# A change to a kernel

A Trainium2 kernel in Tile for eight cores. Each change is traced through the code before it is run; then its result is given, and at the end why.

## The inputs

From the reference program:

~~~python
D_MODEL = 1024
BATCH = 1
SEQ = 1024
DEPTH = 1
GRID_W = 64
CTX_LEN = 256
D_MIX = D_MODEL
SSD_WIDTH = D_MIX // 2
SSD_HEADDIM = 64
SSD_HEADS = SSD_WIDTH // SSD_HEADDIM
SSD_GROUPS = 2
HEADS_PER_GROUP = SSD_HEADS // SSD_GROUPS
SSD_STATE = 128
SSD_CONV = 3
SSD_CHUNK = 128
XBC_WIDTH = SSD_WIDTH + 2 * SSD_GROUPS * SSD_STATE
FNET_WIDTH = D_MIX // 4
FNET_GROUPS = 4
FNET_GDIM = FNET_WIDTH // FNET_GROUPS
POOL_WINDOWS = (2, 4, 8, 16)
POOL_WIDTH = D_MIX // 4
POOL_GDIM = POOL_WIDTH // len(POOL_WINDOWS)
D_FF = 256 * ((8 * D_MODEL // 3 + 255) // 256)
FFN_CONV = 3
OFF_Z = 0
OFF_XBC = OFF_Z + SSD_WIDTH
OFF_DT = OFF_XBC + XBC_WIDTH
OFF_FNET = OFF_DT + 2 * SSD_HEADS
OFF_POOL = OFF_FNET + FNET_WIDTH
N_IN = OFF_POOL + POOL_WIDTH
ALPHA = (2.0 * DEPTH) ** 0.25
BETA = (8.0 * DEPTH) ** -0.25
EPS = 1e-6
kernel_name = "hybrid_ssd_fourier_pool_convffn_prefix"
~~~

The reference program's inputs, by name, type and shape, before any split over the cores:

~~~text
x: bfloat16 [1, 1024, 1024]
c: bfloat16 [1, 1024]
ctx: bfloat16 [1, 256, 1024]
c_ctx: bfloat16 [1024]
w_ada: bfloat16 [1, 1024, 6144]
b_ada: bfloat16 [1, 6144]
w_in: bfloat16 [1, 1024, 2064]
ssd_conv_w: bfloat16 [1, 3, 1024]
ssd_conv_b: bfloat16 [1, 1024]
ssd_dt_bias: bfloat16 [1, 2, 8]
ssd_a_log: bfloat16 [1, 2, 8]
ssd_d: bfloat16 [1, 8]
ssd_norm_w: bfloat16 [1, 512]
fnet_w: bfloat16 [1, 4, 64, 64]
pool_w: bfloat16 [1, 4, 64, 64]
pool_scale: bfloat16 [1, 256]
w_out: bfloat16 [1, 1024, 1024]
ln1_g: bfloat16 [1, 1024]
ln1_b: bfloat16 [1, 1024]
ffn_w_up: bfloat16 [1, 1024, 5632]
ffn_conv_w: bfloat16 [1, 3, 3, 5632]
ffn_conv_b: bfloat16 [1, 5632]
ffn_w_down: bfloat16 [1, 2816, 1024]
ln2_g: bfloat16 [1, 1024]
ln2_b: bfloat16 [1, 1024]
~~~

## The kernel

This version passes the check below. Parts that the changes do not touch are left out, as marked.

~~~python
import numpy as np
import ml_dtypes
import concourse.bass as bass
from concourse import mybir
from concourse.kernels.custom_comms import mesh
F32 = mybir.dt.float32
BF = mybir.dt.bfloat16
ACT = mybir.ActivationFunctionType
ALU = mybir.AluOpType
G8 = [list(range(8))]
ALPHA = 2.0 ** 0.25
EPS = 1e-6
def input_shard_spec():
    r = ("core_a", "core_b", "hbm")
    return {
        "x": (None, r, None),
        "ctx": (None, r, None),
        "ssd_dt_bias": (None, None, r),
        "ssd_a_log": (None, None, r),
        "ssd_d": (None, r),
        "fnet_w": (None, ("core_a", "core_b"), None, "hbm"),
        "pool_w": (None, ("core_a", "core_b"), None, "hbm"),
        "pool_scale": (None, r),
    }
def _tables():
    i = np.arange(128)
    t, s = i[:, None], i[None, :]
    ident = (t == s).astype(np.float64)
# ... lines 29 to 37 left out
    ec = np.zeros((128, 8, 2, 128))
# ... lines 39 to 49 left out
    band = np.zeros((8, 128, 5, 128))
# ... lines 51 to 67 left out
def kernel(tc, ins, outs):
    nc = tc.nc
    out = outs[0]
    A = {k: v[:] for k, v in ins.items()}
# ... lines 72 to 76 left out
    pid = nc.partition_id()
    pid4 = pid // 4
    pid2 = pid // 2
    act = nc.scalar.activation
    V = nc.vector
    PE = nc.tensor
    P = nc.gpsimd
    from contextlib import ExitStack
    with ExitStack() as es:
# ... lines 86 to 89 left out
        pac = es.enter_context(tc.psum_pool(name="pac", bufs=1))
        EN = mybir.EngineType
        es.enter_context(tc.manual_schedule(engines={EN.PE, EN.Activation, EN.DVE, EN.SP}))
        def T(name, shape, dt=BF, tag=None):
            return pool.tile(shape, dt, name=name, tag=tag or name)
        def MM(shape, dt=F32):
            return pmm.tile(shape, dt, name="mm", tag="mm")
        def SM(shape, dt=F32):
            return psm.tile(shape, dt, name="sm", tag="sm")
# ... lines 99 to 104 left out
        s2 = T("s2", [128, 128])
# ... lines 106 to 120 left out
        ident = cst[:, 0:128]
# ... lines 122 to 131 left out
        wxd = T("wxd", [128, 2, 8, 2])
        wc = T("wc", [128, 8, 192])
        gx = T("gx", [64, 56, 64])
        w16 = T("w16", [128, 8, 2, 8])
        wi = A["w_in"][0].rearrange("(k p) c -> p k c", p=128)
        sc4 = T("sc4", [128, 5])
        cw, cb = A["ssd_conv_w"][0], A["ssd_conv_b"]
        brow = T("brow", [1, 192])
        q.dma_start(out=winA[0][:], in_=wi[:, :, bass.ds(pid * 64 + 512, 64)])
        q.dma_start(out=winA[1][:], in_=wi[:, :, bass.ds(pid * 64, 64)])
        q.dma_start(out=winA[2][:], in_=wi[:, :, bass.ds(pid4 * 128 + 1024, 128)])
        q.dma_start(out=sc4[:, 0:2], in_=A["ssd_dt_bias"].rearrange("o d h -> o (d h)").to_broadcast([128, 2]))
        q.dma_start(out=sc4[:, 2:4], in_=A["ssd_a_log"].rearrange("o d h -> o (d h)").to_broadcast([128, 2]))
        q.dma_start(out=sc4[:, 4:5], in_=A["ssd_d"].to_broadcast([128, 1]))
        q.dma_start(out=s2[0:3, 0:64], in_=cw[:, bass.ds(pid * 64, 64)])
        q.dma_start(out=s2[3:6, :], in_=cw[:, bass.ds(pid4 * 128 + 512, 128)])
        q.dma_start(out=s2[6:9, :], in_=cw[:, bass.ds(pid4 * 128 + 768, 128)])
        q.dma_start(out=w16[:].rearrange("p k d h -> p k (d h)"), in_=wi[:, :, 1536:1552])
        q.dma_start(out=winB[0][:], in_=wi[:, :, bass.ds(pid4 * 128 + 1280, 128)])
        q.dma_start(out=winB[1][:], in_=wi[:, :, bass.ds(pid2 * 64 + 1552, 64)])
        q.dma_start(out=winB[2][:], in_=wi[:, :, bass.ds(pid2 * 64 + 1808, 64)])
        q.dma_start(out=cst[:, 128:1056], in_=cst_d[:, 128:1056])
        q.dma_start(out=s2[9:10, :], in_=cb[:, bass.ds(pid4 * 128 + 512, 128)])
        q.dma_start(out=s2[10:11, :], in_=cb[:, bass.ds(pid4 * 128 + 768, 128)])
        q.dma_start(out=s2[12:20, 64:128], in_=A["ssd_norm_w"][0].rearrange("(r p) -> r p", p=64))
        fw, fb = A["ffn_conv_w"][0], A["ffn_conv_b"]
        CW = (128, 128, 96)
        for h in range(2):
            q.dma_start(out=s2[20 + 3 * h:22 + 3 * h, :], in_=fb[:, bass.ds(pid * 352 + h * 2816, 256)].rearrange("o (k p) -> (o k) p", p=128))
            q.dma_start(out=s2[22 + 3 * h:23 + 3 * h, 0:96], in_=fb[:, bass.ds(pid * 352 + (h * 2816 + 256), 96)])
        q.dma_start(out=brow[:, 0:64], in_=cb[:, bass.ds(pid * 64, 64)])
        q.dma_start(out=brow[:, 64:192], in_=cb[:, bass.ds(pid4 * 128 + 512, 128)])
        fnw = T("fnw", [64, 32])
        plw = T("plw", [128, 32])
        pls = T("pls", [128, 32])
        q.dma_start(out=fnw[:], in_=A["fnet_w"][0, 0])
        c64 = T("c64", [64, 8, 2, 64])
        ec = T("ec", [128, 8, 2, 128])
        band = T("band", [128, 5, 128])
        q.dma_start(out=c64[:].rearrange("p a b c -> p (a b c)"), in_=c64_d[:, :])
        q.dma_start(out=wada[:, :, 256:768], in_=wa[:, :, bass.ds(pid * 512 + 2048, 512)])
        wout = T("wout", [128, 8, 1024])
        wo = A["w_out"][0]
        q.dma_start(out=wout[64:128], in_=wo[0:512].rearrange("(r p) c -> p r c", p=64))
        q.dma_start(out=plw[64:128, :], in_=A["pool_w"][0, 0])
        q.dma_start(out=pls[64:128, :], in_=A["pool_scale"].to_broadcast([64, 32]))
        r3 = T("r3", [66, 3, 32])
# ... lines 179 to 187 left out
        lnb = T("lnb", [128, 2, 1024])
        lnc = T("lnc", [128, 2, 1024])
# ... lines 190 to 195 left out
        for i, nm in enumerate(("ln2_g", "ln2_b")):
            q.dma_start(out=lnc[:, i], in_=A[nm].to_broadcast([128, 1024]))
        def rpow(mv, e):
            p = mv.shape[0]
            P.tensor_scalar(mv[:, 3:4], mv[:, 1:2], e, None, ALU.add)
            return P.tensor_tensor(mv[:, 3:4], mv[:, 3:4], nh[0:p, 0:1], ALU.pow).ins
        def aggr(name, st, p, e):
            mv = wk.tile([p, 4], F32, name=name + "mv", tag="lnmv")
            V.bn_aggr(mv[:, 0:2], st[:].rearrange("p a b -> p (a b)"))
            return mv, rpow(mv, e)
        def bstat(name, p):
            return wk.tile([p, 2, 6], F32, name=name + "st", tag="lnst")
        AG = "R p f -> S p R f"
        fl = lambda a: a.rearrange("p k t -> p (k t)")
        def gather(parts, stream):
            with tc.collective(replica_groups=G8, shared_outs=[o for o, _, _ in parts], sems=len(parts), stream=stream) as cc:
                incs = [cc.remote_dma_broadcast_einops(o, i, remote_sem=cc.sems[n], repeat=pat) for n, (o, i, pat) in enumerate(parts)]
                for n, (o, i, pat) in enumerate(parts):
                    cc.wait_inc(cc.sems[n], incs[n], acquire=[o])
        def warm(n):
            t_ = MM([128, 512])
            for _ in range(n):
                PE.matmul(t_[:], lhsT=ident, rhs=xn[:, 0:512], start=True, stop=True)
# ... lines 219 to 225 left out
        ux = T("ux", [128, 1026])
        uB = T("uB", [128, 1026])
        uC = T("uC", [128, 1026])
# ... lines 229 to 261 left out
        px = SM([128, 8, 128], BF)
# ... lines 263 to 275 left out
        warm(8)
        def hx(h, k):
            return hTx[k // 4][:, 4 * h:4 * h + 4, k % 4, :]
        hcf = hcc[:].rearrange("p k r t -> p k (r t)")
# ... lines 280 to 282 left out
        WA = ((0, 64), (64, 128), (128, 256))
        WB = ((0, 128), (128, 192), (192, 256))
# ... lines 285 to 294 left out
        fp = T("fp", [128, 1024])
        def mmk(ps, i, h, ks):
            for k in ks:
                PE.matmul(ps[:], lhsT=(wxA, wxB)[i // 2][:, k, i % 2 * 128:i % 2 * 128 + 128], rhs=hx(h, k), start=k == 0, stop=k == 7)
        def pbias(ps, i):
            parts = ([(winA[0], 0, 64), (winA[1], 64, 128)], [(winA[2], 0, 128)], [(winB[0], 0, 128)], [(winB[1], 0, 64), (winB[2], 64, 128)])[i]
            for w_, a, b in parts:
                for k in range(8):
                    PE.matmul(ps[a:b], lhsT=w_[:, k], rhs=shb[:, k], start=k == 0, stop=k == 7)
        bu = T("bu", [128, 6, 2], F32)
        blocks = [(i, h, MM([128, 512])) for i in range(2) for h in range(2)]
        for i, h, ps in blocks:
            mmk(ps, i, h, range(4))
        pbA = SM([128, 2, 2])
        for i in range(2):
            pbias(pbA[:, i], i)
        V.tensor_copy(bu[:, 0:2], pbA[:])
        V.tensor_copy(wdt[:], w16[:, :, :, bass.ds(V.partition_id(), 1)].rearrange("p k d h -> p k (d h)"))
        for v in range(2):
            V.tensor_tensor(wxd[:, v], wdt[:], sc1[:, :, v:v + 1].to_broadcast([128, 8, 2]), ALU.mult)
        for k in range(8):
            for i, (a, b) in enumerate(WB):
                V.tensor_scalar(wxB[:, k, a:b], winB[i][:, k], sc1[:, k, 0:1], None, ALU.mult)
        for i, h, ps in blocks:
            mmk(ps, i, h, range(4, 8))
            if i == 0:
                V.tensor_scalar(ux[:, 1 + 512 * h:513 + 512 * h], ps[:], bu[:, 0, 0:1], None, ALU.add)
            else:
                act(uB[:, 1 + 512 * h:513 + 512 * h], ps[:], ACT.Identity, bias=bu[:, 1, 0:1])
        pdt = SM([128, 10, 2])
        for c in list(range(2, 10)) + [0, 1]:
            for k in range(8):
                l = hcf[:, k, 128 * c:128 * c + 128] if c < 2 else hTx[k // 4][:, c - 2, k % 4, :]
                r = wxd[:, 1 if c < 2 else 0, k]
                PE.matmul(pdt[:, c], lhsT=l, rhs=r, start=k == 0, stop=k == 7)
        pbB = SM([128, 4, 2])
        for v in range(2):
            for k in range(8):
                PE.matmul(pbB[:, 2 + v], lhsT=shb[:, k, v:v + 1].to_broadcast([128, 128]), rhs=wdt[:, k], start=k == 0, stop=k == 7)
        for i in range(2):
            pbias(pbB[:, i], 2 + i)
        V.tensor_copy(bu[:, 2:6], pbB[:])
        V.tensor_tensor(bu[:, 4:6], bu[:, 4:6], sc4[:, 0:2].unsqueeze(1).to_broadcast([128, 2, 2]), ALU.add)
        dv = T("dv", [128, 10, 2], F32)
        V.tensor_tensor(dv[:, 0:2], pdt[:, 0:2], bu[:, 5:6].to_broadcast([128, 2, 2]), ALU.add)
        V.tensor_tensor(dv[:, 2:10], pdt[:, 2:10], bu[:, 4:5].to_broadcast([128, 8, 2]), ALU.add)
        dtmp = T("dtmp", [128, 10, 2], F32)
        act(dtmp[:], dv[:], ACT.Abs)
        act(dtmp[:], dtmp[:], ACT.Exp, scale=-1.0)
        act(dtmp[:], dtmp[:], ACT.Ln, bias=1.0)
        dt = T("dt", [128, 2, 10], F32)
        V.scalar_tensor_tensor(dt[:].rearrange("p d c -> p c d"), dv[:], 0.0, dtmp[:], ALU.max, ALU.add)
        dA = T("dA", [128, 2, 10])
        V.scalar_tensor_tensor(dA[:], dt[:], -1.0, ea[:].unsqueeze(2).to_broadcast([128, 2, 10]), ALU.mult, ALU.mult)
        spk = T("spk", [128, 4, 2, 8, 128])
        U, E, ecs, W = (spk[:, i] for i in range(4))
        for d in range(2):
            V.tensor_tensor(U[:, d], (m_gt, m_lt)[d].unsqueeze(1).to_broadcast([128, 8, 128]),
                            dA[:, d, 2:10].unsqueeze(2).to_broadcast([128, 8, 128]), ALU.mult)
        for h in range(2):
            ps = MM([128, 512])
            mmk(ps, 2, h, range(8))
            V.tensor_scalar(uC[:, 1 + 512 * h:513 + 512 * h], ps[:], bu[:, 2, 0:1], None, ALU.add)
        pg = SM([64, 16, 32])
        for m in range(16):
            PE.matmul(pg[:, m], lhsT=c64[:, m // 2, m % 2], rhs=fnw[:], start=True, stop=True)
        act(gx[:, 0:8].rearrange("p a b -> p (a b)"), pg[:].rearrange("p a b -> p (a b)"), ACT.Copy)
        for i in range(1, 7):
            P.tensor_copy(gx[:, i * 8:i * 8 + 8], gx[:, 0:8])
        pa2 = SM([128, 4])
        for j in range(4):
            for k in range(8):
                PE.matmul(pa2[:, j:j + 1], lhsT=wada[:, k, 256 + j * 128:384 + j * 128], rhs=cs[:, 0, k:k + 1], start=k == 0, stop=k == 7)
        ms2 = T("ms2", [128, 4], F32)
        V.tensor_tensor(ms2[:], pa2[:], s1t[:, 2:6], ALU.add)
        ma2 = T("ma2", [128, 8, 4], F32)
        gather([(ma2[:], ms2[:], AG)], "ada")
# ... lines 372 to 385 left out
        V.tensor_copy(colb[:], ps2[:, 0:16])
        pd = SM([128, 4, 10])
        PE.matmul(pd[:, 0], lhsT=m_gt, rhs=dA[:, 0], start=True, stop=True)
        PE.matmul(pd[:, 1], lhsT=m_lt, rhs=dA[:, 1], start=True, stop=True)
        PE.matmul(pd[:, 2:4], lhsT=ones, rhs=dA[:], start=True, stop=True)
        dec = T("dec", [128, 4, 10], F32)
        act(dec[:], pd[:], ACT.Exp)
        wst = T("wst", [128, 2, 10])
        V.tensor_tensor(wst[:], dec[:, 0:2], dt[:], ALU.mult)
        dtb = T("dtb", [128, 2, 10])
        V.tensor_copy(dtb[:], dt[:])
        dg1 = T("dg1", [128, 9, 128])
        V.tensor_tensor(dg1[:], ident.unsqueeze(1).to_broadcast([128, 9, 128]), colb[:, 0:9].unsqueeze(2).to_broadcast([128, 9, 128]), ALU.mult)
        di = T("di", [128, 128])
        V.tensor_scalar(di[:], ident, sc4[:, 4:5], None, ALU.mult)
        def decay(d, h):
            vm = (v_le, v_ge)[d]
            ps = MM([128, 4, 128])
            PE.matmul(ps[:], lhsT=ident, rhs=(neg_f, neg_b)[d].unsqueeze(1).to_broadcast([128, 4, 128]), start=True, stop=False, skip_group_check=True)
            for c in range(4):
                PE.matmul(ps[:, c], lhsT=U[:, d, 4 * h + c], rhs=vm, start=False, stop=c == 3, skip_group_check=True)
            act(E[:, d, 4 * h:4 * h + 4], ps[:], ACT.Exp)
            pe = MM([128, 4, 128])
            for c in range(4):
                i = 2 + 4 * h + c
                PE.matmul(pe[:, c], lhsT=dA[:, d, i:i + 1].to_broadcast([128, 128]), rhs=vm, start=True, stop=True)
            act(ecs[:, d, 4 * h:4 * h + 4], pe[:], ACT.Exp)
        def proj_f(h):
            ps = MM([128, 512])
            mmk(ps, 3, h, range(8))
            V.tensor_scalar(fp[:, 512 * h:512 * h + 512], ps[:], bu[:, 3, 0:1], None, ALU.add)
# ... lines 417 to 426 left out
        gb = T("gb", [128, 2, 1024])
        def gates(i):
            for h in range(2):
                ps = SM([128, 4, 128])
                for b in range(4):
                    n = i * 8 + h * 4 + b
                    PE.matmul(ps[:, b], lhsT=gcol[:, n:n + 1].to_broadcast([128, 128]), rhs=ident, start=True, stop=True)
                act(gb[:, i, 512 * h:512 * h + 512].rearrange("p (a b) -> p a b", a=4), ps[:], ACT.Copy, scale=1.0 / ALPHA)
# ... lines 435 to 447 left out
        X = T("X", [128, 10, 64])
        Bt = T("Bt", [128, 10, 128])
        BT = T("BT", [128, 1024])
        CT = T("CT", [128, 1024])
        sz = T("sz", [128, 1024])
        Xw = T("Xw", [128, 10, 2, 64])
        def conv_tok(ps, src, off, kind, n, bo):
            for tp in range(3):
                PE.matmul(ps, lhsT=src[:, off + tp:off + tp + 128], rhs=dg1[0:src.shape[0], kind * 3 + tp, 0:n], start=tp == 0, stop=False)
            PE.matmul(ps, lhsT=ones[0:1, :], rhs=brow[:, bo:bo + n], start=False, stop=True)
        def conv_ch(dst, src, kind, bc, h):
            ps = MM([128, 512])
            for tp in range(3):
                PE.matmul(ps[:], lhsT=dg1[:, kind * 3 + tp], rhs=src[:, 512 * h + tp:512 * h + tp + 512], start=tp == 0, stop=tp == 2)
            act(dst[:, 512 * h:512 * h + 512], ps[:], ACT.Silu, bias=col[:, bc:bc + 1])
        ps = MM([128, 8, 64])
        for c in range(8):
            conv_tok(ps[:, c], ux[0:64], c * 128, 0, 64, 0)
        act(X[:, 2:10], ps[:], ACT.Silu)
        ps = MM([128, 2, 64])
        for c in range(2):
            conv_tok(ps[:, c], ucx[:], c * 128, 0, 64, 0)
        act(X[:, 0:2], ps[:], ACT.Silu)
        for h in range(2):
            conv_ch(BT, uB, 1, 9, h)
        ps = MM([128, 2, 128])
        for c in range(2):
            conv_tok(ps[:, c], ucB[:], c * 128, 1, 128, 64)
        act(Bt[:, 0:2], ps[:], ACT.Silu)
        for d in range(2):
            V.tensor_tensor(Xw[:, :, d], X[:], wst[:, d].unsqueeze(2).to_broadcast([128, 10, 64]), ALU.mult)
        pbt = SM([128, 8, 128], BF)
        for c in range(8):
            PE.transpose(pbt[:, c], BT[:, c * 128:c * 128 + 128], ident)
        V.tensor_copy(Bt[:, 2:6], pbt[:, 0:4])
        act(Bt[:, 6:10], pbt[:, 4:8], ACT.Copy)
        for h in range(2):
            conv_ch(CT, uC, 2, 10, h)
        Hs = T("Hs", [128, 2, 10, 64], F32)
        S = T("S", [128, 10, 2, 64], F32)
        for c0, n in ((0, 2), (2, 4), (6, 4)):
            ps = MM([128, n, 128])
            for c in range(n):
                PE.matmul(ps[:, c], lhsT=Bt[:, c0 + c], rhs=Xw[:, c0 + c].rearrange("p d e -> p (d e)"), start=True, stop=True)
            act(S[:, c0:c0 + n].rearrange("p c d e -> p c (d e)"), ps[:], ACT.Copy)
        act(sz[64:128], ux[64:128, 1:1025], ACT.Silu)
        order = ([0, 1, 2, 3, 4, 5, 6, 7, 8], [1, 0, 9, 8, 7, 6, 5, 4, 3])
        CE = T("CE", [128, 2, 8, 128])
        Hb = T("Hb", [128, 2, 8, 64])
        pgs = []
        for h in range(2):
            pgm = MM([128, 4, 128])
            for c in range(4):
                o = (4 * h + c) * 128
                PE.matmul(pgm[:, c], lhsT=BT[:, o:o + 128], rhs=CT[:, o:o + 128], start=True, stop=True)
            pgs.append(pgm)
        for d in range(2):
            V.tensor_copy(Hs[:, d, 0], S[:, order[d][0], d])
        for i in range(1, 9):
            for d in range(2):
                c = order[d][i]
                V.scalar_tensor_tensor(Hs[:, d, i], Hs[:, d, i - 1], dec[:, 2 + d, c:c + 1], S[:, c, d], ALU.mult, ALU.add)
            if i == 4:
                act(Hb[:, :, 0:4], Hs[:, :, 1:5], ACT.Copy)
            if i in (3, 5):
                h = i // 2 - 1
                V.tensor_tensor(W[:, 0, 4 * h:4 * h + 4], Ec[:, 4 * h:4 * h + 4], pgs[h][:], ALU.mult)
        act(Hb[:, 0, 4:8], Hs[:, 0, 5:9], ACT.Copy)
        V.tensor_copy(Hb[:, 1, 4:8], Hs[:, 1, 5:9])
        for d in range(2):
            P.tensor_tensor(CE[:, d].rearrange("p c l -> p (c l)"), CT[:], ecs[:, d].rearrange("p c l -> p (c l)"), ALU.mult)
        mixT = T("mixT", [128, 8, 128])
        yp = pac.tile([128, 8, 128], F32, name="acc", tag="acc")
        plx = T("plx", [128, 32])
        V.tensor_tensor(plx[64:128], plw[64:128], pls[64:128], ALU.mult)
        pq = MM([128, 512])
        for a in range(8):
            r = gx[:, 0:7 * a + 1:a, :] if a else gx[:, 0:1, :].to_broadcast([64, 8, 64])
            PE.matmul(pq[:], lhsT=fp[0:64, a * 128:a * 128 + 128], rhs=r, start=a == 0, stop=a == 7)
        Q = T("Q", [128, 8, 2, 32])
        pp = SM([128, 8, 32])
        for a in range(8):
            PE.matmul(pp[:, a], lhsT=fp[64:128, a * 128:a * 128 + 128], rhs=plx[64:128, :], start=True, stop=True)
        pk = T("pk", [128, 8, 32])
        act(pk[:], pp[:], ACT.Copy)
        act(Q[:].rearrange("p a b c -> p (a b c)"), pq[:], ACT.Copy)
        for h in range(2):
            po = MM([128, 4, 128])
            for b in range(4):
                a = 4 * h + b
                o = po[32:64, b]
                PE.matmul(o, lhsT=pk[:, a], rhs=band[:, 0 if a == 0 else 2 if a == 7 else 1], start=True, stop=False)
                if a > 0:
                    PE.matmul(o, lhsT=pk[:, a - 1], rhs=band[:, 3], start=False, stop=a == 7)
                if a < 7:
                    PE.matmul(o, lhsT=pk[:, a + 1], rhs=band[:, 4], start=False, stop=True)
            act(mixT[32:64, 4 * h:4 * h + 4], po[32:64], ACT.Copy)
        for h in range(2):
            pf = MM([32, 4, 128])
            for b in range(4):
                for ri in range(2):
                    PE.matmul(pf[:, b], lhsT=Q[:, 4 * h + b, ri], rhs=ec[:, 4 * h + b, ri], start=ri == 0, stop=ri == 1)
            act(mixT[0:32].rearrange("p s t -> p (s t)").rearrange("p (q b) -> p b q", b=8)[:, 4 * h:4 * h + 4], pf[:], ACT.Copy)
        for c in range(8):
            o = yp[64:128, c]
            PE.matmul(o, lhsT=X[:, 2 + c], rhs=di[:], start=c % 4 == 0, stop=False, skip_group_check=True)
            PE.matmul(o, lhsT=X[:, 2 + c], rhs=W[:, 0, c], start=False, stop=False, skip_group_check=True)
        for c in range(8):
            o = yp[64:128, c]
            PE.matmul(o, lhsT=Hb[:, 0, c], rhs=CE[:, 0, c], start=False, stop=False, skip_group_check=True)
            PE.matmul(o, lhsT=Hb[:, 1, 7 - c], rhs=CE[:, 1, c], start=False, stop=True, skip_group_check=True)
        for h in range(2):
            V.tensor_tensor(mixT[64:128, 4 * h:4 * h + 4], yp[64:128, 4 * h:4 * h + 4], sz[64:128, 512 * h:512 * h + 512].rearrange("p (c l) -> p c l", c=4), ALU.mult)
        rx = T("rx", [128, 8, 128])
        mesh.tile_mesh_alltoall_device(tc, rx[:], mixT[:], replica_groups=G8, stream="h")
        nc.scalar.preload_act_table_set("natural_log_exp_and_others")
        r3p = T("r3p", [66, 32, 3])
        P.tensor_copy(r3p[:], r3[:].rearrange("p d c -> p c d"))
        pb2 = SM([128, 6])
        for i in range(6):
            h, j = divmod(i, 3)
            for k in range(8):
                PE.matmul(pb2[0:CW[j], i:i + 1], lhsT=wup[:, k, h, j * 128:j * 128 + CW[j]], rhs=sh2[:, k:k + 1], start=k == 0, stop=k == 7)
        pw3 = SM([96, 66], BF)
        PE.transpose(pw3[:], r3p[:].rearrange("p c d -> p (c d)"), ident[0:66, 0:66])
        bup = T("bup", [128, 6], F32)
        for i in range(2):
# ... lines 575 to 579 left out
        wdn1 = [T("wdn1%d" % i, [128, 2, 1024], tag=("wxA", "wxB", "wc", "ec")[i]) for i in range(4)]
        def wdn(j, r):
            return wdn1[r // 2][0:CW[j], r % 2] if j == 1 else wdn02[j // 2][0:CW[j], r]
        q.dma_start(out=wdn02[0][:], in_=wd[0:128])
# ... lines 584 to 588 left out
        for g in range(2):
            V.tensor_tensor(sq[64:128, 4 * g:4 * g + 4], rx[64:128, 4 * g:4 * g + 4], rx[64:128, 4 * g:4 * g + 4], ALU.mult)
            for r in range(4):
                PE.matmul(pr[64:128, g], lhsT=ones[64:128, 0:64], rhs=sq[64:128, 4 * g + r], start=r == 0, stop=r == 3)
        act(lr[64:128], pr[64:128], ACT.Ln, scale=1.0 / 256, bias=epsc[64:128, 0:1])
        act(rr[64:128], lr[64:128], ACT.Exp, scale=-0.5)
        for g in range(2):
            V.tensor_tensor(rx[64:128, 4 * g:4 * g + 4], rx[64:128, 4 * g:4 * g + 4], rr[64:128, g:g + 1].to_broadcast([64, 4, 128]), ALU.mult)
        for t_ in (wdn02[1], wdn1[0], wdn1[1], wdn1[2], wdn1[3]):
            V.tensor_copy(t_[0:1, 0, 0:1], rr[64:65, 0, 0:1])
        for i in range(4):
            q.dma_start(out=wdn1[i][:], in_=wd[128:256, 2 * i:2 * i + 2])
        q.dma_start(out=wdn02[1][0:96], in_=wd[256:352])
        gates(1)
        nc.scalar.preload_act_table_set("gelu_apprx_tanh_and_others")
        z = pac.tile([128, 1024], F32, name="acc", tag="acc")
        st1 = bstat("l1", 128)
        for h in range(2):
            o = z[:, 512 * h:512 * h + 512]
            PE.matmul(o, lhsT=ident, rhs=xt[:, 512 * h:512 * h + 512], start=True, stop=False)
            for r in range(8):
                PE.matmul(o, lhsT=rx[:, r], rhs=wout[:, r, 512 * h:512 * h + 512], start=False, stop=r == 7)
        kst = T("kst", [96, 66, 32])
        P.tensor_tensor(kst[:], i3.unsqueeze(1).to_broadcast([96, 66, 32]), wcol[:].unsqueeze(2).to_broadcast([96, 66, 32]), ALU.mult)
        for k in range(8):
            V.tensor_scalar(wup[:, k].rearrange("p h c -> p (h c)"), wup[:, k].rearrange("p h c -> p (h c)"), sc2[:, k:k + 1], None, ALU.mult)
        for h in range(2):
            V.bn_stats(st1[:, h], z[:, 512 * h:512 * h + 512])
        m1, _ = aggr("l1", st1, 128, EP1)
        x1 = T("x1", [128, 1024])
        x1f = T("x1f", [128, 1024], tag="BT")
        st2 = T("st2", [128, 2, 6], F32)
        for h in range(2):
            sl = slice(512 * h, 512 * h + 512)
            V.scalar_tensor_tensor(x1f[:, sl], z[:, sl], m1[:, 0:1], lnb[:, 0, sl], ALU.subtract, ALU.mult)
        for h in range(2):
            sl = slice(512 * h, 512 * h + 512)
            V.scalar_tensor_tensor(x1[:, sl], x1f[:, sl], m1[:, 3:4], lnb[:, 1, sl], ALU.mult, ALU.add)
            V.bn_stats(st2[:, h], x1[:, sl])
        m2, _ = aggr("l2", st2, 128, EPS)
        xn2 = T("xn2", [128, 1024], tag="CT")
        px = SM([128, 8, 128], BF)
        h2s = T("h2s", [128, 8, 128], tag="hsx")
        warm(6)
        for h in range(2):
            V.tensor_scalar(xn2[:, 512 * h:512 * h + 512], x1[:, 512 * h:512 * h + 512], m2[:, 0:1], m2[:, 3:4], ALU.subtract, ALU.mult)
            for k in range(4 * h, 4 * h + 4):
                PE.transpose(px[:, k], xn2[:, k * 128:k * 128 + 128], ident)
        act(h2s[:, 0:4], px[:, 0:4], ACT.Copy)
        V.tensor_copy(h2s[:, 4:8], px[:, 4:8])
        h2x = [T("h2%d" % i, [128, 8, 4, 128], tag="hT%d" % i) for i in range(2)]
        gather([(h2x[i][:].rearrange("p r k t -> p r (k t)"), fl(h2s[:, 4 * i:4 * i + 4]), AG) for i in range(2)], "h")
        warm(10)
        ap_ = [T("ap%d" % i, [128, 18, 66], tag=("Hs", "S", "hcc", "CE", "Xw", "Bt")[i]) for i in range(6)]
        for a in ap_:
            P.memset(a[:, 0:1], 0.0)
            P.memset(a[:, 17:18], 0.0)
            P.memset(a[:, 1:17, 0:1], 0.0)
            P.memset(a[:, 1:17, 65:66], 0.0)
        hr = [T("hr%d" % j, [128, 8, 128], tag=("ux", "uB", "uC")[j]) for j in range(3)]
        gg = T("gg", [128, 1024], tag="sz")
        stk0 = T("stk0", [96, 4, 1056], tag="gx")
        stk12 = T("stk12", [96, 2, 4, 1056], tag="wout")
        stk = [stk0[:], stk12[:, 0], stk12[:, 1]]
        seq = [3, 0, 4, 1, 5, 2]
        def up(i, h, ks, ps):
            hf, j = divmod(i, 3)
            w_ = CW[j]
            for k in ks:
                PE.matmul(ps[0:w_], lhsT=wup[:, k, hf, j * 128:j * 128 + w_], rhs=h2x[k // 4][:, 4 * h:4 * h + 4, k % 4, :], start=k == 0, stop=k == 7)
        def up_out(n, h, ps):
            i = seq[n]
            w_ = CW[i % 3]
            act(ap_[i][0:w_, 1 + 8 * h:9 + 8 * h, 1:65], ps[0:w_].rearrange("p (a b) -> p a b", a=8), ACT.Identity, bias=bup[0:w_, i:i + 1])
        def stack(n):
            i = seq[n]
            nb = CW[i % 3] // 32
            src = ap_[i][:].rearrange("p a b -> p (a b)")
            for b in range(nb):
                w0 = src[32 * b:32 * b + 32, 0:1056]
                win3 = bass.AP(w0.tensor, w0.offset, [list(w0.ap[0]), [66, 3], [1, 1056]])
                q.dma_start(out=stk[n % 3][:, b, :], in_=win3)
        KI = lambda blk, dx: (blk // 11) * 33 + dx * 11 + blk % 11
        hid = [wk.tile([128, 8, 128], BF, name="hid", tag="hid") for j in range(3)]
        def conv(n):
            i = seq[n]
            hf, j = divmod(i, 3)
            nb = CW[j] // 32
            w_ = CW[j]
            for h in range(2):
# ... lines 679 to 686 left out
                if hf:
                    act(gg[0:w_, 512 * h:512 * h + 512], pv, ACT.Gelu_apprx_tanh, bias=bias)
                else:
                    V.scalar_tensor_tensor(hid[j][0:w_, 4 * h:4 * h + 4].rearrange("p a b -> p (a b)"), pv, bias, gg[0:w_, 512 * h:512 * h + 512], ALU.add, ALU.mult)
            if not hf:
                mesh.tile_mesh_alltoall_device(tc, hr[j][0:w_], hid[j][0:w_], replica_groups=G8, stream="h")
        def wdn_scale(j):
            for r in range(8):
                V.tensor_tensor(wdn(j, r), wdn(j, r), gb[0:CW[j], 1], ALU.mult)
        z2 = pac.tile([128, 1024], F32, name="acc", tag="acc")
        def down(j):
            w_ = CW[j]
            for h in range(2):
                o = z2[:, 512 * h:512 * h + 512]
                if j == 0:
                    PE.matmul(o, lhsT=ident, rhs=x1[:, 512 * h:512 * h + 512], start=True, stop=False)
                for r in range(8):
                    PE.matmul(o, lhsT=hr[j][0:w_, r], rhs=wdn(j, r)[:, 512 * h:512 * h + 512], start=False, stop=(j == 2 and r == 7))
        fb4 = [(n, h, MM([128, 512])) for n in range(2) for h in range(2)]
        for n, h, ps in fb4:
            up(seq[n], h, range(4), ps)
        for n, h, ps in fb4:
# ... lines 709 to 723 left out
        down(0)
        conv(5)
        down(1)
        down(2)
        st3 = bstat("l3", 128)
        for h in range(2):
            V.bn_stats(st3[:, h], z2[:, 512 * h:512 * h + 512])
        m3, _ = aggr("l3", st3, 128, EP1)
        y1 = T("y1", [128, 1024], tag="xn")
        yo = T("yo", [128, 1024], tag="cn")
        for p in range(2):
            sl = slice(512 * p, 512 * p + 512)
            V.scalar_tensor_tensor(y1[:, sl], z2[:, sl], m3[:, 0:1], lnc[:, 0, sl], ALU.subtract, ALU.mult)
        for p in range(4):
            sl = slice(256 * p, 256 * p + 256)
            V.scalar_tensor_tensor(yo[:, sl], y1[:, sl], m3[:, 3:4], lnc[:, 1, sl], ALU.mult, ALU.add)
        ya = [T("ya%d" % p, [128, 8, 512], tag="hT%d" % p) for p in range(2)]
        gather([(ya[p // 2][:, :, 256 * (p % 2):256 * (p % 2) + 256], yo[:, 256 * p:256 * p + 256], AG) for p in range(4)], "h")
        for p in range(4):
            q.dma_start(out=out[0].rearrange("(r p) d -> p r d", p=128)[:, :, 256 * p:256 * p + 256], in_=ya[p // 2][:, :, 256 * (p % 2):256 * (p % 2) + 256])
~~~

## The check

Each version is built for the chip and then run in the instruction-level simulator with its race detector on. The run must end, and the outputs must be finite and agree with the reference within bounds. A version can fail by a data race, a semaphore race, a deadlock, NaN or inf, wrong values, a read of memory that it has not written, or a refusal by the build. The simulator fills memory that was never written with NaN and refuses most reads of bytes that still belong to an earlier tile. Tile gives a tile its slot at its first write; tiles of one tag take their slots in the order in which the code first writes them, while other ready work may be reordered; a deadlock over slots is found when the kernel is built.

## Change 1, to the kernel above

~~~diff
--- before.py
+++ after.py
@@ -146,19 +146,19 @@
         q.dma_start(out=s2[0:3, 0:64], in_=cw[:, bass.ds(pid * 64, 64)])
         q.dma_start(out=s2[3:6, :], in_=cw[:, bass.ds(pid4 * 128 + 512, 128)])
         q.dma_start(out=s2[6:9, :], in_=cw[:, bass.ds(pid4 * 128 + 768, 128)])
+        q.dma_start(out=s2[9:10, :], in_=cb[:, bass.ds(pid4 * 128 + 512, 128)])
+        q.dma_start(out=s2[10:11, :], in_=cb[:, bass.ds(pid4 * 128 + 768, 128)])
+        q.dma_start(out=s2[12:20, 64:128], in_=A["ssd_norm_w"][0].rearrange("(r p) -> r p", p=64))
+        fw, fb = A["ffn_conv_w"][0], A["ffn_conv_b"]
+        CW = (128, 128, 96)
+        for h in range(2):
+            q.dma_start(out=s2[20 + 3 * h:22 + 3 * h, :], in_=fb[:, bass.ds(pid * 352 + h * 2816, 256)].rearrange("o (k p) -> (o k) p", p=128))
+            q.dma_start(out=s2[22 + 3 * h:23 + 3 * h, 0:96], in_=fb[:, bass.ds(pid * 352 + (h * 2816 + 256), 96)])
         q.dma_start(out=w16[:].rearrange("p k d h -> p k (d h)"), in_=wi[:, :, 1536:1552])
         q.dma_start(out=winB[0][:], in_=wi[:, :, bass.ds(pid4 * 128 + 1280, 128)])
         q.dma_start(out=winB[1][:], in_=wi[:, :, bass.ds(pid2 * 64 + 1552, 64)])
         q.dma_start(out=winB[2][:], in_=wi[:, :, bass.ds(pid2 * 64 + 1808, 64)])
         q.dma_start(out=cst[:, 128:1056], in_=cst_d[:, 128:1056])
-        q.dma_start(out=s2[9:10, :], in_=cb[:, bass.ds(pid4 * 128 + 512, 128)])
-        q.dma_start(out=s2[10:11, :], in_=cb[:, bass.ds(pid4 * 128 + 768, 128)])
-        q.dma_start(out=s2[12:20, 64:128], in_=A["ssd_norm_w"][0].rearrange("(r p) -> r p", p=64))
-        fw, fb = A["ffn_conv_w"][0], A["ffn_conv_b"]
-        CW = (128, 128, 96)
-        for h in range(2):
-            q.dma_start(out=s2[20 + 3 * h:22 + 3 * h, :], in_=fb[:, bass.ds(pid * 352 + h * 2816, 256)].rearrange("o (k p) -> (o k) p", p=128))
-            q.dma_start(out=s2[22 + 3 * h:23 + 3 * h, 0:96], in_=fb[:, bass.ds(pid * 352 + (h * 2816 + 256), 96)])
         q.dma_start(out=brow[:, 0:64], in_=cb[:, bass.ds(pid * 64, 64)])
         q.dma_start(out=brow[:, 64:192], in_=cb[:, bass.ds(pid4 * 128 + 512, 128)])
         fnw = T("fnw", [64, 32])
@@ -308,13 +308,13 @@
         pbA = SM([128, 2, 2])
         for i in range(2):
             pbias(pbA[:, i], i)
-        V.tensor_copy(bu[:, 0:2], pbA[:])
         V.tensor_copy(wdt[:], w16[:, :, :, bass.ds(V.partition_id(), 1)].rearrange("p k d h -> p k (d h)"))
         for v in range(2):
             V.tensor_tensor(wxd[:, v], wdt[:], sc1[:, :, v:v + 1].to_broadcast([128, 8, 2]), ALU.mult)
-        for k in range(8):
-            for i, (a, b) in enumerate(WB):
+        for i, (a, b) in enumerate(WB):
+            for k in range(8):
                 V.tensor_scalar(wxB[:, k, a:b], winB[i][:, k], sc1[:, k, 0:1], None, ALU.mult)
+        V.tensor_copy(bu[:, 0:2], pbA[:])
         for i, h, ps in blocks:
             mmk(ps, i, h, range(4, 8))
             if i == 0:
@@ -322,15 +322,23 @@
             else:
                 act(uB[:, 1 + 512 * h:513 + 512 * h], ps[:], ACT.Identity, bias=bu[:, 1, 0:1])
         pdt = SM([128, 10, 2])
-        for c in list(range(2, 10)) + [0, 1]:
+        pbB = SM([128, 4, 2])
+        psC = [MM([128, 512]) for h in range(2)]
+        def dtchunk(c):
             for k in range(8):
                 l = hcf[:, k, 128 * c:128 * c + 128] if c < 2 else hTx[k // 4][:, c - 2, k % 4, :]
-                r = wxd[:, 1 if c < 2 else 0, k]
-                PE.matmul(pdt[:, c], lhsT=l, rhs=r, start=k == 0, stop=k == 7)
-        pbB = SM([128, 4, 2])
+                PE.matmul(pdt[:, c], lhsT=l, rhs=wxd[:, 1 if c < 2 else 0, k], start=k == 0, stop=k == 7)
+        for k in range(8):
+            mmk(psC[0], 2, 0, [k])
+            dtchunk(2 + k)
+        dtchunk(0)
+        mmk(psC[1], 2, 1, [0, 1, 2])
+        dtchunk(1)
+        mmk(psC[1], 2, 1, [3, 4])
         for v in range(2):
             for k in range(8):
                 PE.matmul(pbB[:, 2 + v], lhsT=shb[:, k, v:v + 1].to_broadcast([128, 128]), rhs=wdt[:, k], start=k == 0, stop=k == 7)
+        mmk(psC[1], 2, 1, [5, 6, 7])
         for i in range(2):
             pbias(pbB[:, i], 2 + i)
         V.tensor_copy(bu[:, 2:6], pbB[:])
@@ -352,9 +360,7 @@
             V.tensor_tensor(U[:, d], (m_gt, m_lt)[d].unsqueeze(1).to_broadcast([128, 8, 128]),
                             dA[:, d, 2:10].unsqueeze(2).to_broadcast([128, 8, 128]), ALU.mult)
         for h in range(2):
-            ps = MM([128, 512])
-            mmk(ps, 2, h, range(8))
-            V.tensor_scalar(uC[:, 1 + 512 * h:513 + 512 * h], ps[:], bu[:, 2, 0:1], None, ALU.add)
+            V.tensor_scalar(uC[:, 1 + 512 * h:513 + 512 * h], psC[h][:], bu[:, 2, 0:1], None, ALU.add)
         pg = SM([64, 16, 32])
         for m in range(16):
             PE.matmul(pg[:, m], lhsT=c64[:, m // 2, m % 2], rhs=fnw[:], start=True, stop=True)
@@ -394,6 +400,8 @@
         V.tensor_tensor(wst[:], dec[:, 0:2], dt[:], ALU.mult)
         dtb = T("dtb", [128, 2, 10])
         V.tensor_copy(dtb[:], dt[:])
+        plx = T("plx", [128, 32])
+        V.tensor_tensor(plx[64:128], plw[64:128], pls[64:128], ALU.mult)
         dg1 = T("dg1", [128, 9, 128])
         V.tensor_tensor(dg1[:], ident.unsqueeze(1).to_broadcast([128, 9, 128]), colb[:, 0:9].unsqueeze(2).to_broadcast([128, 9, 128]), ALU.mult)
         di = T("di", [128, 128])
@@ -460,6 +468,7 @@
             for tp in range(3):
                 PE.matmul(ps[:], lhsT=dg1[:, kind * 3 + tp], rhs=src[:, 512 * h + tp:512 * h + tp + 512], start=tp == 0, stop=tp == 2)
             act(dst[:, 512 * h:512 * h + 512], ps[:], ACT.Silu, bias=col[:, bc:bc + 1])
+        act(sz[64:128], ux[64:128, 1:1025], ACT.Silu)
         ps = MM([128, 8, 64])
         for c in range(8):
             conv_tok(ps[:, c], ux[0:64], c * 128, 0, 64, 0)
@@ -490,8 +499,8 @@
             for c in range(n):
                 PE.matmul(ps[:, c], lhsT=Bt[:, c0 + c], rhs=Xw[:, c0 + c].rearrange("p d e -> p (d e)"), start=True, stop=True)
             act(S[:, c0:c0 + n].rearrange("p c d e -> p c (d e)"), ps[:], ACT.Copy)
-        act(sz[64:128], ux[64:128, 1:1025], ACT.Silu)
         order = ([0, 1, 2, 3, 4, 5, 6, 7, 8], [1, 0, 9, 8, 7, 6, 5, 4, 3])
+        mixT = T("mixT", [128, 8, 128])
         CE = T("CE", [128, 2, 8, 128])
         Hb = T("Hb", [128, 2, 8, 64])
         pgs = []
@@ -501,6 +510,34 @@
                 o = (4 * h + c) * 128
                 PE.matmul(pgm[:, c], lhsT=BT[:, o:o + 128], rhs=CT[:, o:o + 128], start=True, stop=True)
             pgs.append(pgm)
+        pq = MM([128, 512])
+        for a in range(8):
+            r = gx[:, 0:7 * a + 1:a, :] if a else gx[:, 0:1, :].to_broadcast([64, 8, 64])
+            PE.matmul(pq[:], lhsT=fp[0:64, a * 128:a * 128 + 128], rhs=r, start=a == 0, stop=a == 7)
+        Q = T("Q", [128, 8, 2, 32])
+        pp = SM([128, 8, 32])
+        for a in range(8):
+            PE.matmul(pp[:, a], lhsT=fp[64:128, a * 128:a * 128 + 128], rhs=plx[64:128, :], start=True, stop=True)
+        pk = T("pk", [128, 8, 32])
+        act(pk[:], pp[:], ACT.Copy)
+        act(Q[:].rearrange("p a b c -> p (a b c)"), pq[:], ACT.Copy)
+        for h in range(2):
+            po = MM([128, 4, 128])
+            for b in range(4):
+                a = 4 * h + b
+                o = po[32:64, b]
+                PE.matmul(o, lhsT=pk[:, a], rhs=band[:, 0 if a == 0 else 2 if a == 7 else 1], start=True, stop=False)
+                if a > 0:
+                    PE.matmul(o, lhsT=pk[:, a - 1], rhs=band[:, 3], start=False, stop=a == 7)
+                if a < 7:
+                    PE.matmul(o, lhsT=pk[:, a + 1], rhs=band[:, 4], start=False, stop=True)
+            act(mixT[32:64, 4 * h:4 * h + 4], po[32:64], ACT.Copy)
+        for h in range(2):
+            pf = MM([32, 4, 128])
+            for b in range(4):
+                for ri in range(2):
+                    PE.matmul(pf[:, b], lhsT=Q[:, 4 * h + b, ri], rhs=ec[:, 4 * h + b, ri], start=ri == 0, stop=ri == 1)
+            act(mixT[0:32].rearrange("p s t -> p (s t)").rearrange("p (q b) -> p b q", b=8)[:, 4 * h:4 * h + 4], pf[:], ACT.Copy)
         for d in range(2):
             V.tensor_copy(Hs[:, d, 0], S[:, order[d][0], d])
         for i in range(1, 9):
@@ -516,48 +553,17 @@
         V.tensor_copy(Hb[:, 1, 4:8], Hs[:, 1, 5:9])
         for d in range(2):
             P.tensor_tensor(CE[:, d].rearrange("p c l -> p (c l)"), CT[:], ecs[:, d].rearrange("p c l -> p (c l)"), ALU.mult)
-        mixT = T("mixT", [128, 8, 128])
-        yp = pac.tile([128, 8, 128], F32, name="acc", tag="acc")
-        plx = T("plx", [128, 32])
-        V.tensor_tensor(plx[64:128], plw[64:128], pls[64:128], ALU.mult)
-        pq = MM([128, 512])
-        for a in range(8):
-            r = gx[:, 0:7 * a + 1:a, :] if a else gx[:, 0:1, :].to_broadcast([64, 8, 64])
-            PE.matmul(pq[:], lhsT=fp[0:64, a * 128:a * 128 + 128], rhs=r, start=a == 0, stop=a == 7)
-        Q = T("Q", [128, 8, 2, 32])
-        pp = SM([128, 8, 32])
-        for a in range(8):
-            PE.matmul(pp[:, a], lhsT=fp[64:128, a * 128:a * 128 + 128], rhs=plx[64:128, :], start=True, stop=True)
-        pk = T("pk", [128, 8, 32])
-        act(pk[:], pp[:], ACT.Copy)
-        act(Q[:].rearrange("p a b c -> p (a b c)"), pq[:], ACT.Copy)
-        for h in range(2):
-            po = MM([128, 4, 128])
-            for b in range(4):
-                a = 4 * h + b
-                o = po[32:64, b]
-                PE.matmul(o, lhsT=pk[:, a], rhs=band[:, 0 if a == 0 else 2 if a == 7 else 1], start=True, stop=False)
-                if a > 0:
-                    PE.matmul(o, lhsT=pk[:, a - 1], rhs=band[:, 3], start=False, stop=a == 7)
-                if a < 7:
-                    PE.matmul(o, lhsT=pk[:, a + 1], rhs=band[:, 4], start=False, stop=True)
-            act(mixT[32:64, 4 * h:4 * h + 4], po[32:64], ACT.Copy)
-        for h in range(2):
-            pf = MM([32, 4, 128])
-            for b in range(4):
-                for ri in range(2):
-                    PE.matmul(pf[:, b], lhsT=Q[:, 4 * h + b, ri], rhs=ec[:, 4 * h + b, ri], start=ri == 0, stop=ri == 1)
-            act(mixT[0:32].rearrange("p s t -> p (s t)").rearrange("p (q b) -> p b q", b=8)[:, 4 * h:4 * h + 4], pf[:], ACT.Copy)
+        yp = [pac.tile([128, 4, 128], F32, name="acc%d" % h, tag="acc%d" % h) for h in range(2)]
         for c in range(8):
-            o = yp[64:128, c]
+            o = yp[c // 4][64:128, c % 4]
             PE.matmul(o, lhsT=X[:, 2 + c], rhs=di[:], start=c % 4 == 0, stop=False, skip_group_check=True)
             PE.matmul(o, lhsT=X[:, 2 + c], rhs=W[:, 0, c], start=False, stop=False, skip_group_check=True)
         for c in range(8):
-            o = yp[64:128, c]
+            o = yp[c // 4][64:128, c % 4]
             PE.matmul(o, lhsT=Hb[:, 0, c], rhs=CE[:, 0, c], start=False, stop=False, skip_group_check=True)
             PE.matmul(o, lhsT=Hb[:, 1, 7 - c], rhs=CE[:, 1, c], start=False, stop=True, skip_group_check=True)
         for h in range(2):
-            V.tensor_tensor(mixT[64:128, 4 * h:4 * h + 4], yp[64:128, 4 * h:4 * h + 4], sz[64:128, 512 * h:512 * h + 512].rearrange("p (c l) -> p c l", c=4), ALU.mult)
+            V.tensor_tensor(mixT[64:128, 4 * h:4 * h + 4], yp[h][64:128], sz[64:128, 512 * h:512 * h + 512].rearrange("p (c l) -> p c l", c=4), ALU.mult)
         rx = T("rx", [128, 8, 128])
         mesh.tile_mesh_alltoall_device(tc, rx[:], mixT[:], replica_groups=G8, stream="h")
         nc.scalar.preload_act_table_set("natural_log_exp_and_others")
@@ -601,10 +607,10 @@
         q.dma_start(out=wdn02[1][0:96], in_=wd[256:352])
         gates(1)
         nc.scalar.preload_act_table_set("gelu_apprx_tanh_and_others")
-        z = pac.tile([128, 1024], F32, name="acc", tag="acc")
+        z = [pac.tile([128, 512], F32, name="acc%d" % h, tag="acc%d" % h) for h in range(2)]
         st1 = bstat("l1", 128)
         for h in range(2):
-            o = z[:, 512 * h:512 * h + 512]
+            o = z[h][:]
             PE.matmul(o, lhsT=ident, rhs=xt[:, 512 * h:512 * h + 512], start=True, stop=False)
             for r in range(8):
                 PE.matmul(o, lhsT=rx[:, r], rhs=wout[:, r, 512 * h:512 * h + 512], start=False, stop=r == 7)
@@ -613,29 +619,29 @@
         for k in range(8):
             V.tensor_scalar(wup[:, k].rearrange("p h c -> p (h c)"), wup[:, k].rearrange("p h c -> p (h c)"), sc2[:, k:k + 1], None, ALU.mult)
         for h in range(2):
-            V.bn_stats(st1[:, h], z[:, 512 * h:512 * h + 512])
+            V.bn_stats(st1[:, h], z[h][:])
         m1, _ = aggr("l1", st1, 128, EP1)
         x1 = T("x1", [128, 1024])
         x1f = T("x1f", [128, 1024], tag="BT")
         st2 = T("st2", [128, 2, 6], F32)
         for h in range(2):
             sl = slice(512 * h, 512 * h + 512)
-            V.scalar_tensor_tensor(x1f[:, sl], z[:, sl], m1[:, 0:1], lnb[:, 0, sl], ALU.subtract, ALU.mult)
+            V.scalar_tensor_tensor(x1f[:, sl], z[h][:], m1[:, 0:1], lnb[:, 0, sl], ALU.subtract, ALU.mult)
         for h in range(2):
             sl = slice(512 * h, 512 * h + 512)
-            V.scalar_tensor_tensor(x1[:, sl], x1f[:, sl], m1[:, 3:4], lnb[:, 1, sl], ALU.mult, ALU.add)
+            (V, P)[h].scalar_tensor_tensor(x1[:, sl], x1f[:, sl], m1[:, 3:4], lnb[:, 1, sl], ALU.mult, ALU.add)
             V.bn_stats(st2[:, h], x1[:, sl])
         m2, _ = aggr("l2", st2, 128, EPS)
         xn2 = T("xn2", [128, 1024], tag="CT")
-        px = SM([128, 8, 128], BF)
+        pxs = [SM([128, 4, 128], BF) for h in range(2)]
         h2s = T("h2s", [128, 8, 128], tag="hsx")
         warm(6)
         for h in range(2):
             V.tensor_scalar(xn2[:, 512 * h:512 * h + 512], x1[:, 512 * h:512 * h + 512], m2[:, 0:1], m2[:, 3:4], ALU.subtract, ALU.mult)
             for k in range(4 * h, 4 * h + 4):
-                PE.transpose(px[:, k], xn2[:, k * 128:k * 128 + 128], ident)
-        act(h2s[:, 0:4], px[:, 0:4], ACT.Copy)
-        V.tensor_copy(h2s[:, 4:8], px[:, 4:8])
+                PE.transpose(pxs[h][:, k - 4 * h], xn2[:, k * 128:k * 128 + 128], ident)
+        act(h2s[:, 0:4], pxs[0][:], ACT.Copy)
+        V.tensor_copy(h2s[:, 4:8], pxs[1][:])
         h2x = [T("h2%d" % i, [128, 8, 4, 128], tag="hT%d" % i) for i in range(2)]
         gather([(h2x[i][:].rearrange("p r k t -> p r (k t)"), fl(h2s[:, 4 * i:4 * i + 4]), AG) for i in range(2)], "h")
         warm(10)
@@ -693,11 +699,11 @@
         def wdn_scale(j):
             for r in range(8):
                 V.tensor_tensor(wdn(j, r), wdn(j, r), gb[0:CW[j], 1], ALU.mult)
-        z2 = pac.tile([128, 1024], F32, name="acc", tag="acc")
+        z2 = [pac.tile([128, 512], F32, name="acc%d" % h, tag="acc%d" % h) for h in range(2)]
         def down(j):
             w_ = CW[j]
             for h in range(2):
-                o = z2[:, 512 * h:512 * h + 512]
+                o = z2[h][:]
                 if j == 0:
                     PE.matmul(o, lhsT=ident, rhs=x1[:, 512 * h:512 * h + 512], start=True, stop=False)
                 for r in range(8):
@@ -727,13 +733,13 @@
         down(2)
         st3 = bstat("l3", 128)
         for h in range(2):
-            V.bn_stats(st3[:, h], z2[:, 512 * h:512 * h + 512])
+            V.bn_stats(st3[:, h], z2[h][:])
         m3, _ = aggr("l3", st3, 128, EP1)
         y1 = T("y1", [128, 1024], tag="xn")
         yo = T("yo", [128, 1024], tag="cn")
         for p in range(2):
             sl = slice(512 * p, 512 * p + 512)
-            V.scalar_tensor_tensor(y1[:, sl], z2[:, sl], m3[:, 0:1], lnc[:, 0, sl], ALU.subtract, ALU.mult)
+            V.scalar_tensor_tensor(y1[:, sl], z2[p][:], m3[:, 0:1], lnc[:, 0, sl], ALU.subtract, ALU.mult)
         for p in range(4):
             sl = slice(256 * p, 256 * p + 256)
             V.scalar_tensor_tensor(yo[:, sl], y1[:, sl], m3[:, 3:4], lnc[:, 1, sl], ALU.mult, ALU.add)
~~~

### Trace

1. The hunks, in order.
 a. Loads into `s2` rows 9, 10, 12:20 and 20:26 move ahead of `w16`, `winB` and `cst`; `fw, fb, CW` move with them.
 b. `V.tensor_copy(bu[:, 0:2], pbA[:])` moves behind the `wxB` scaling, whose two loops are exchanged.
 c. `pdt`, `pbB` (tag sm) and `psC[0..1]` (tag mm) interleave on PE; the `uC` evacuation reads `psC[h]`.
 d. `plx` moves up to follow `dtb`; the `sz` Silu moves ahead of the token convolutions.
 e. `pq`, `pp`, `po` and `pf` move between `pgs` and the `Hs` scan, and `mixT` moves ahead of `CE`.
 f. `yp`, `z` and `z2` become two one-bank tiles each, tags `acc0` and `acc1`.
 g. The second half of `x1` moves to GpSimd; `px` becomes `pxs`, two sm tiles.

2. Hunk a. Does a moved load use a later name or overwrite a row already consumed? It uses `cb`, `A`, `pid` and `s2`, set above. Rows 9, 10, 12:20, 20:22, 22, 23:25 and 25 are disjoint from 0:9. Between the old and new places stand only DMAs to other tiles. `CW` is defined earlier than before. The bytes written are unchanged; the reader of `s2` is left out but comes later in either order.

3. Hunk b, values. For i=0, (a,b)=(0,128), k=0..7; then (128,192), then (192,256). The same 24 writes occur, each reading `winB[i][:, k]` and `sc1[:, k, 0:1]`. `bu[:, 0:2]` is still written before `V.tensor_scalar(ux..., bu[:, 0, 0:1])`, and the ACT reader of `bu[:, 1, 0:1]` follows in the code. Can V now block PE in a cycle? V at `wxB` waits for loads and `sc1`; PE's second halves, `mmk(ps, i, h, range(4, 8))` with i in 0..1, read `wxA` and `hTx`, not `wxB` or `bu`. No cycle.

4. Hunk c, slots. The lines giving pool sizes are left out, but the uses bound them. `blocks` holds four mm tiles before any evacuation, so mm has at least four. In the old order V copies `pbB` before it reads `pdt` in `dv`, so sm has at least two. With two banks for acc that makes eight, so the counts are four and two if no further PSUM pool exists.
 New order: first writes are `psC[0]`, `pdt`, `psC[1]`, `pbB`. `psC[0]` needs a slot from `blocks`; block (0,0) is evacuated by V into `ux` after its k=7 matmul, which precedes on PE. `psC[1]` needs a slot from `blocks`, likewise. `pdt` and `pbB` are the two sm tiles; `pbA` is released by the `bu[:, 0:2]` copy, whose PE work is already issued and which stands behind the `wxB` scaling of step 3. The next sm tile, `pg`, waits at most for `dv` and the `bu[:, 2:6]` copy, whose PE inputs precede `pg`. No mm tile is written before `uC` releases `psC`, as far as the printed lines go.

5. Hunk c, coverage. `psC[0]` takes k=0..7, one per trip, with `dtchunk(2)` to `dtchunk(9)` behind them: chunks 2..9, then 0 and 1, all ten. `psC[1]` takes [0,1,2], [3,4], [5,6,7]: start at 0, stop at 7. The left operand is `wxB[:, k, 0:128]` for i=2, scaled before in V's code; the right is `hx(h, k)`. Does interleaving break accumulation? The Trainium skill's PSUM page says that a `first_mm` clears bits only in its own bank and quadrants; `psC[1]`, `pdt` and `pbB` are separate tiles in separate banks. Within `pdt` and `pbB` each column group closes before the next opens, and nothing accumulates there afterwards. `uC` then reads `bu[:, 2]`, written by the `bu[:, 2:6]` copy. Closed.

6. Hunk d. `plw[64:128]` and `pls[64:128]` are loaded far above, and `plx[64:128]` is the only part read. `ux[64:128, 1:1025]` is written by both V evacuations (1..512, 513..1024) long before the moved Silu. `sz` is allocated above the new place. The old and new readers are the same.

7. Hunk e, inputs. `pq` reads `fp[0:64]` and `gx`; `pp` reads `fp[64:128]`. `proj_f` is defined above, and its calls must be in left-out lines: no call is printed between the new place and the old one, so they precede both. `gx` slices 8..55 come from GpSimd copies. `band`, `ec` and `Q` are in place; `mixT` is now created before its first writes by ACT. Columns and partitions are as before: 32:64 from `po`, 0:32 from `pf`.

8. Hunk e, slots: is there a cycle now that `pgs` stays unread while more mm tiles are written? With four slots in rotation: `pgs[0]` a, `pgs[1]` b, `pq` c, `po`(0) d, `po`(1) a, `pf`(0) b, `pf`(1) c. PE at `po`(1) may wait for `W[:, 0, 0:4]`, which V does at i=3; `pf`(0) may wait for the W of i=5. V up to i=5 reads `S` (ACT copies already ahead of `pk` in ACT's order), `dec`, `Ec` and `pgs`. None comes from `po`, `pf` or an ACT instruction behind them. The ACT copy of `Hb` at i=4 queues behind the `po` and `pf` copies, but V does not wait for it before i=5. If the pool hands out any free slot, the wait is shorter. The wait ends; the lines creating `Ec` are left out but stand above. PE then reaches `yp`, which needs `Hb`, `CE` and `W`, all reachable.

9. Hunk f. `[128, 4, 128]` and `[128, 512]` in F32 are 2 KiB, one bank each, so two tags take the two banks that `acc` held. `yp[c // 4][64:128, c % 4]`: c=0 and c=4 carry start, c=3 is column 3 of tile 0, c=7 column 3 of tile 1. One start per bank, as the skill's rule for shared banks asks; the later columns find clear bits and overwrite, then add. V reads `yp[h][64:128]`, shape [64,4,128], equal to the `sz` view. `z[h]` starts once in its own bank; `z2[h]` starts at j=0 and stops at j=2, r=7. `z` waits for V's read of `yp`, `z2` for the `x1f` reads of `z`; both lie ahead in V's code. `y1` uses `z2[p]`, p=0,1. All printed uses are converted. Whether a left-out line uses `acc` cannot be seen.

10. Hunk g, GpSimd. At h=1 the operands are `x1f` (SBUF bf16), `m1[:, 3:4]` (SBUF F32 [128,1]), `lnb` (SBUF) and `x1` (SBUF). No PSUM operand, so the skill's ban does not bite. Is `scalar_tensor_tensor` with a pointer scalar accepted on that engine? The printed GpSimd calls are `tensor_tensor`, `tensor_copy`, `memset` and `tensor_scalar` with an immediate; the Trainium skill does not say either way for this form. That stays an open risk of refusal. Ordering: `x1f[:, 512:1024]` is written by V, `m1[:, 3:4]` by GpSimd's own pow; `V.bn_stats(st2[:, 1], ...)` reads after. Tile derives these edges. GpSimd is outside the manual order, and `kst` ahead of it may delay it, not block it.

11. Hunk g, `pxs`. Two sm tiles, each [128,4,128] bf16, 1 KiB within a bank. Index `k - 4 * h` runs 0..3. ACT copies `pxs[0]`, V copies `pxs[1]`, from separate banks. Slots come from the `gates(1)` tiles, read by ACT before. `warm` uses mm. V writes both halves of `xn2` before its own `pxs[1]` copy. No cycle; every byte of `h2s` is written.

12. Weighing. No step gives a certain fault. The riskiest dataflow change is PSUM held through step 8, closed by the W reads at i=3 and i=5, which need nothing later on PE or ACT. The residual risk is a build refusal of the GpSimd instruction, then unseen PSUM use. The forecast is a pass.

Verdict before the run: it passes the check (chance of passing: 80 in 100).

### Result

The version was refused by the build.

~~~text
ValueError: I-1266: Engine Pool is invalid for TensorScalarPtr instruction. Must be DVE. A scalar_tensor_tensor runs only on the Vector engine (DVE), and the compiler refuses the program. Use nc.vector.scalar_tensor_tensor
~~~

## Trying a fix

Step 10 left this open as its risk of refusal. The message settles it: `(V, P)[h].scalar_tensor_tensor(x1[:, sl], ...)` picks `P` at h=1, and engine Pool is invalid for that instruction, which must run on DVE. The repair issues both halves of `x1` from `V`; no other printed `P` call has this form.

~~~diff
--- before.py
+++ after.py
@@ -630,5 +630,5 @@
         for h in range(2):
             sl = slice(512 * h, 512 * h + 512)
-            (V, P)[h].scalar_tensor_tensor(x1[:, sl], x1f[:, sl], m1[:, 3:4], lnb[:, 1, sl], ALU.mult, ALU.add)
+            V.scalar_tensor_tensor(x1[:, sl], x1f[:, sl], m1[:, 3:4], lnb[:, 1, sl], ALU.mult, ALU.add)
             V.bn_stats(st2[:, h], x1[:, sl])
         m2, _ = aggr("l2", st2, 128, EPS)
~~~

Both halves of `x1` are again written on the Vector engine as in the passing kernel, so the refusal goes. The rest of the change stays. A second fault may have been hidden by the early refusal: a PSUM total above eight banks, a slot wait among the mm or sm tiles, or a left-out line that still uses the old names. The recount of four mm, two sm and two acc banks speaks for a pass. Chance of passing: 77 in 100.

The patched version passed the check.

The pass confirms that the refusal came from this instruction alone. The patch cures the fault and adds no order that the kernel before the change lacked. It gives up the GpSimd share of `x1`; `pxs` and the other hunks stay, though none was tested alone. A `P.tensor_tensor` multiply and add with a broadcast, as `kst` uses, might keep that share, untried. The patched version was not run on a chip.

## Why change 1 failed

The deciding rule is the build's own: `scalar_tensor_tensor` is accepted on the Vector engine only. It comes from the message; operand memory, ordering and slots play no part. Before the change `V` issued this line for both halves.

On a chip. The build refuses this version, so no program exists and nothing reaches a chip.

The trace in hindsight. Step 10 reached the line and asked the right question, whether GpSimd accepts this form. It then left the answer as "an open risk of refusal", and step 12 ranked it as residual and forecast a pass. Checking operand memory answered only the PSUM ban.

The printed code leaned the other way. Each printed `scalar_tensor_tensor` of the passing kernel is on `V`, and the Pool compute calls that step 10 lists include none. The Trainium skill's Vector engine page names the operation among those whose start partitions are compared. This was the one new pair of engine and operation, without any precedent in the printed code, which called for a far lower chance than 80.

The patched version differs from the refused one in this line only, and its pass contradicts none of the slot arguments of steps 4, 8, 9 and 11.

To carry over. When a change moves a `scalar_tensor_tensor` from the Vector engine to GpSimd, check whether that engine has the instruction at all, apart from where its operands lie; the build accepts it on the Vector engine only.
